# A change to a kernel

A Trainium2 kernel in raw Bass. Each change is traced through the code before it is run; then its result is given, and at the end why.

## The inputs

From the reference program:

~~~python
D_MODEL = 1024
BATCH = 1
SEQ = 1024
DEPTH = 1
N_MEM = 256
GDN_HEADS = 4
GDN_HEAD_DIM = 128
GDN_CONV = 4
GDN_CHUNK = 64
SWA_HEADS = 8
SWA_HEAD_DIM = 64
DILATED_BRANCHES = ((128, 1), (512, 4), (2048, 16))
SWA_BLOCK = 128
MEM_HEADS = 4
MEM_HEAD_DIM = D_MODEL // MEM_HEADS
D_FF = 2816
EPS = 1e-6
GDN_W = GDN_HEADS * GDN_HEAD_DIM
SWA_W = SWA_HEADS * SWA_HEAD_DIM
MIX_W = GDN_W + SWA_W
IN_SIZES = (GDN_W, GDN_W, GDN_W, GDN_W, GDN_HEADS, GDN_HEADS, SWA_W, SWA_W, SWA_W)
IN_COLS = sum(IN_SIZES)
IN_SPLITS = tuple(int(c) for c in np.cumsum(IN_SIZES)[:-1])
kernel_name = "hybrid_gdn_dilated_alibi_macaron_sandwich"
_drawn_inputs = setup_inputs
def setup_inputs(seed: int = 0) -> dict:
    key = jax.random.key(seed)
    ks = iter(jax.random.split(key, 40))
    nrm = lambda shape, fan_in: jax.random.normal(next(ks), shape, jnp.float32) * (fan_in ** -0.5)
    gain = lambda n: 1.0 + 0.05 * jax.random.normal(next(ks), (DEPTH, n), jnp.float32)
    x = jax.random.normal(next(ks), (BATCH, SEQ, D_MODEL), jnp.float32)
    mem = jax.random.normal(next(ks), (BATCH, N_MEM, D_MODEL), jnp.float32)
    a_log = jnp.log(jax.random.uniform(next(ks), (DEPTH, GDN_HEADS), jnp.float32, 1.0, 16.0))
    dt = jnp.exp(jax.random.uniform(next(ks), (DEPTH, GDN_HEADS), jnp.float32,
                                    np.log(1e-3), np.log(1e-1)))
    dt_bias = dt + jnp.log(-jnp.expm1(-dt))
    return {
        "x": x,
        "mem": mem,
        "ffn1_pre_g": gain(D_MODEL),
        "ffn1_w_gate": nrm((DEPTH, D_MODEL, D_FF), D_MODEL),
        "ffn1_w_up": nrm((DEPTH, D_MODEL, D_FF), D_MODEL),
        "ffn1_w_down": nrm((DEPTH, D_FF, D_MODEL), D_FF),
        "ffn1_post_g": gain(D_MODEL),
        "mix_pre_g": gain(D_MODEL),
        "w_in": nrm((DEPTH, D_MODEL, IN_COLS), D_MODEL),
        "gdn_conv_w": nrm((DEPTH, GDN_CONV, 3 * GDN_W), GDN_CONV),
        "gdn_a_log": a_log,
        "gdn_dt_bias": dt_bias,
        "gdn_norm_g": gain(GDN_HEAD_DIM),
        "w_out": nrm((DEPTH, MIX_W, D_MODEL), MIX_W),
        "mix_post_g": gain(D_MODEL),
        "mem_pre_g": gain(D_MODEL),
        "mem_kv_g": gain(D_MODEL),
        "mem_wq": nrm((DEPTH, D_MODEL, D_MODEL), D_MODEL),
        "mem_wk": nrm((DEPTH, D_MODEL, D_MODEL), D_MODEL),
        "mem_wv": nrm((DEPTH, D_MODEL, D_MODEL), D_MODEL),
        "mem_wo": nrm((DEPTH, D_MODEL, D_MODEL), D_MODEL),
        "mem_post_g": gain(D_MODEL),
        "ffn2_pre_g": gain(D_MODEL),
        "ffn2_w_gate": nrm((DEPTH, D_MODEL, D_FF), D_MODEL),
        "ffn2_w_up": nrm((DEPTH, D_MODEL, D_FF), D_MODEL),
        "ffn2_w_down": nrm((DEPTH, D_FF, D_MODEL), D_FF),
        "ffn2_post_g": gain(D_MODEL),
    }
def setup_inputs(seed=0):
    import zlib
    import numpy as np
    out = dict(_drawn_inputs(seed))
    spreads = {}
    factors = {'ffn2_pre_g': 2.937, 'ffn2_post_g': 4.208}
    for name, (base, spread) in spreads.items():
        noise = np.random.default_rng([zlib.crc32(name.encode()), seed]).standard_normal(out[name].shape)
        drawn = base * np.exp(spread * noise) if base else spread * noise
        out[name] = __import__('jax').numpy.asarray(drawn.astype(out[name].dtype))
    for name, factor in factors.items():
        out[name] = (out[name] * factor).astype(out[name].dtype)
    return out
~~~

## The kernel

This version passes the check below. Parts that the changes do not touch are left out, as marked.

~~~python
from contextlib import ExitStack
import math
import concourse.bass as bass
from concourse import mybir
F32 = mybir.dt.float32
F32R = mybir.dt.float32r
I32 = mybir.dt.int32
ACT = mybir.ActivationFunctionType
ALU = mybir.AluOpType
AXX = mybir.AxisListType.X
P = 128
D = 1024
S = 1024
NMEM = 256
KT = D // P
TOK = 512
HALVES = S // TOK
# ... lines 18 to 23 stand in the diff
GW = GH * GD
AB0 = 4 * GW
# ... lines 26 to 34 left out
def up_parts(nb):
    return [("c", 2 * nb, 1, "ad")]
def dn_parts(c):
    return [("r", CH[c] // 2, TT, "adad" if c == 0 else "dddd")] * 2
N_FF = F0[-1] + CH[-1]
PAIRS = N_FF // 2
WIDE_PARTS = [("w", PAIRS, TT, "adad")]
# ... lines 42 to 47 left out
def ffn_stages(f, h, c0, c1):
    for c in range(c0, c1):
# ... lines 50 to 56 stand in the diff
STAGES += list(ffn_stages(1, 0, 0, 2))
STAGES += [("out1", ROW_PARTS), ("up102a", up_parts(4)), ("q1", [("c", KT, 1, "ad")]), ("up102b", up_parts(2)),
           ("dn102", dn_parts(2)), ("o1", ROW_PARTS), ("up103", up_parts(CH[3])), ("dn103", dn_parts(3))]
STAGES += list(ffn_stages(1, 1, 0, 4))
START = {}
DONE = []
# ... lines 63 to 70 left out
        START[name] = len(DONE)
        for kind, n, tiles, engines in parts:
# ... lines 73 to 115 left out
PRE_GAIN = (4, 0, 0, 1, 1, 2, 3, 2, 3)
POST_GAIN = ("ffn1_post_g", "ffn1_post_g", "mix_post_g", "mem_post_g", "mix_post_g", "mem_post_g",
# ... lines 118 to 129 stand in the diff
N_CONST = 7 + 3 * (1 + len(LEVELS))
N_SMALL = 10
UNITS = AH * TT
# ... lines 133 to 148 stand in the diff
    t = [("idle", 0, 0), ("ab", 0, 0), ("ab", 1, 0), ("idle", 0, 0), ("idle", 0, 0), ("ab", 2, 0)]
    for l in range(TT):
        if h and l == 2:
            t += [("idle", 0, 0)] * 2
# ... lines 153 to 171 left out
def hybrid_layer(nc, t):
    ctx = ExitStack()
    with ctx:
        cursor = [16512]
        def at(name, shape, off, dt=F32):
            return nc.alloc_sbuf_tensor_at(name, shape, dt, offset=off)
# ... lines 178 to 186 left out
        K = 1024
        sm = small("sm", [P, 28, 16])
        assert cursor[0] <= 18432
        XB = 18432
# ... lines 191 to 193 left out
        HA = WL + 12 * K
        HC = HA + 32 * K
        OT = HC + 32 * K
        CZ = OT + 16 * K
# ... lines 198 to 205 left out
        km_ring = at("km_ring", [P, 2, 2, NMEM], XB + 12 * K)
        k_asis = at("k_asis", [P, 2, 2, TOK], XB, F32R)
        q_asis = at("q_asis", [P, 2, 2, TOK], XB + 8 * K, F32R)
        w_raw = at("w_raw", [P, RING, D], WR)
        w_hi = at("w_hi", [P, RING, D], WH, F32R)
# ... lines 211 to 216 stand in the diff
        sg = at("sg", [P, 2, TOK], HC + 24 * K)
        prod = at("prod", [P, 2, TOK], HC + 28 * K)
        res_hc = at("res_hc", [P, TT, D], HC)
        x_half1 = at("x_half1", [P, TT, D], HC)
        act_out = at("act_out", [P, 2, 2, TOK], HC + 16 * K, F32R)
        act_in = at("act_in", [P, 4, 2, 2, TOK], HC, F32R)
        combo = [(at("s1_hi", [P, TT, TOK], HC, F32R), at("s1_lo", [P, TT, TOK], HC + 8 * K, F32R)),
# ... lines 224 to 231 stand in the diff
        part = at("part", [P, 4, TOK], HC + 24 * K)
        oT = at("oT", [P, TT, D], OT)
        res_cz = at("res_cz", [P, TT, D], CZ)
        memx = at("memx", [P, TT, D], CZ)
        km_made = at("km_made", [P, KT, NMEM], OT)
# ... lines 237 to 243 left out
        stage_of = (at("stage0", [P, 8, TOK], OT), at("stage1", [P, 8, TOK], AR))
        qm = (at("qm0", [P, KT, TOK], OT), at("qm1", [P, KT, TOK], CZ))
        km_all = at("km1", [P, KT, NMEM], CZ + 16 * K)
        lc = at("lc", [P, 4, BW], CZ)
# ... lines 248 to 253 stand in the diff
        junk_c = at("junk_c", [P, D], HC + 4 * K)
        ident = small("ident", [P, P])
# ... lines 256 to 259 left out
        g_pre = small("g_pre", [P, 5, KT])
# ... lines 261 to 282 left out
        km_dram = scratch("km_dram", (P, KT, NMEM))
        vm_dram = scratch("vm_dram", (2, P, 2, D), F32R)
        bias_dram = scratch("bias_dram", (AH, P, BW))
        stat_dram = scratch("stat_dram", (AH // 2, 2, TOK, 4))
        RES = (oT, oT, res_hc, oT, res_cz, res_cz, oT, res_cz)
# ... lines 288 to 297 stand in the diff
        def norm_steps(r, q):
            nt = PRE_TILES[q] if q is not None else TT
            steps = [REST] * LEAD.get(q, 0)
# ... lines 301 to 309 left out
        act_stored = [sem("act_stored0"), sem("act_stored1")]
        act_landed = [sem("act_landed0"), sem("act_landed1")]
        whole_ok = sem("whole_ok")
        summed_ok = sem("summed_ok")
        combo_hi = sem("combo_hi")
        combo_lo = sem("combo_lo")
        st_landed = sem("st_landed")
        st_sums = sem("st_sums")
        st_hi = sem("st_hi")
# ... lines 319 to 329 left out
        w_lo_ok = sem("w_lo_ok")
        pe_done = sem("pe_done")
        acc_act = sem("acc_act")
        acc_dve = sem("acc_dve")
        act_hi_ok = sem("act_hi_ok")
        act_lo_ok = sem("act_lo_ok")
# ... lines 336 to 342 left out
        pre_lo = sem("pre_lo")
# ... lines 344 to 352 left out
        kv_made = sem("kv_made")
# ... lines 354 to 438 left out
        def st_source(q):
            t, i = q // 7, q % 7
            return (st_block(t, 0, 0), st_t[:, 0, :], st_t[:, 1, :], st_block(t, 0, 1),
                    st_block(t, 1, 0), st_block(t, 1, 1), st_block(t, 0, 1))[i]
        def st_moving(i, k):
# ... lines 444 to 447 left out
            hi, lo = combo[{1: 0, 2: 1, 4: 2, 5: 3}[i]]
# ... lines 449 to 452 left out
        def by_act(tile, what):
            return 5 * tile + ("p1", "p5", "u2", "gate0", "gate1").index(what) + 1
# ... lines 455 to 461 stand in the diff
        def qk_slot(h, n, part):
            return (stage_r, arena_r)[h][:, STAGING[h][2 * (n % 2) + part], :]
# ... lines 464 to 473 left out
        def _(sp):
            g = [0]
            def load(view, src):
                i = g[0]
                g[0] += 1
                if i >= RING:
                    sp.wait_ge(w_lo_ok, i - RING + 1)
                sp.dma_start(view(w_raw, i), src).then_inc(w_landed[i % RING], 16)
            def up(f, c, j0, j1):
                gate, upw = (t["ffn1_w_gate"], t["ffn1_w_up"]) if f == 0 else (t["ffn2_w_gate"], t["ffn2_w_up"])
                for j in range(j0, j1):
                    load(cview, wcols(gate, (F0[c] + j) * P))
                    load(cview, wcols(upw, (F0[c] + j) * P))
# ... lines 487 to 492 left out
            def act_store(h, tile, slot):
                sp.dma_start(act_dram[h][tile].bitcast(F32), act_out[:, slot].bitcast(F32)).then_inc(act_stored[slot], 16)
            def up_store(h, j, b):
                sp.wait_ge(act_lo_ok, b + 1)
                act_store(h, j, b % 2)
            def st_load(tile):
                slot = tile % 2
                if tile:
                    sp.wait_ge(st_landed, 32 * tile)
                for up_, w in enumerate((t["ffn1_w_gate"], t["ffn1_w_up"])):
                    sp.dma_start(st_raw[:, slot, up_, :].rearrange("p (k n) -> p k n", k=KT),
                                 wcols(w, (SJ0 + tile) * P)).then_inc(st_landed, 16)
            def st_store(tile):
                for h in range(HALVES):
                    sp.wait_ge(act_lo_ok, act_of(tile, h))
                    act_store(h, SJ0 + tile, h)
            n_act = [0]
            def act_load(h, j, user):
                m = n_act[0]
                n_act[0] += 1
                if user is not None:
                    sp.wait_ge(pe_done, DONE[user])
                if m >= 2:
                    sp.wait_ge(act_landed[m % 2], 32 * (m // 2))
                for k in range(2):
                    sp.dma_start(act_in[:, m % 4, k].bitcast(F32), act_dram[h][2 * j + k].bitcast(F32)).then_inc(act_landed[m % 2], 16)
# ... lines 519 to 532 left out
            for k in range(2):
                sp.dma_start(memx[:, k, :], t["mem"][0][k * P:(k + 1) * P, :]).then_inc(mem_in[k], 16)
            load(cview, wcols(t["mem_wk"], 0))
            load(cview, wcols(t["mem_wk"], P))
# ... lines 537 to 553 stand in the diff
                st_store(tile - 2)
# ... lines 555 to 557 left out
            sp.wait_ge(st_lo, 7 * (NST - 1))
            wide_rows(0, 0)
            st_store(NST - 2)
            sp.wait_ge(st_lo, NQ)
            wide_rows(0, 1)
            sp.wait_ge(st_pe, NQ - 5)
            act_load(0, 0, None)
            act_load(0, 1, None)
            wide_rows(1, 0)
# ... lines 567 to 596 stand in the diff
                if m:
# ... lines 598 to 622 left out
        def _(pool):
# ... lines 624 to 628 left out
            def finish():
                if job[0] is not None:
                    for _ in job[0]:
                        pass
                job[0] = None
# ... lines 634 to 865 left out
            def chain(*jobs):
                for j in jobs:
                    yield from j
# ... lines 869 to 873 left out
            pool.dma_start(g_pre[:, 0, :], t["ffn1_pre_g"][0].rearrange("(k p) -> p k", p=P)).then_inc(gain_in[1], 16)
# ... lines 875 to 883 left out
            na, nd = EVC[BANK[START["vm"]] - 1]
            pool.wait_ge(acc_act, na)
            pool.wait_ge(acc_dve, nd)
            pool.dma_start(km_dram, km_made[:]).then_inc(kv_made, 16)
            for _ in norm(None, 2):
# ... lines 889 to 906 stand in the diff
                pass
# ... lines 908 to 929 left out
            pool.wait_ge(pe_done, DONE[START["gdn1"] - 1])
# ... lines 931 to 1003 left out
        def _(pe):
# ... lines 1005 to 1010 left out
            def finish():
                if job[0] is not None:
                    for _ in job[0]:
                        pass
                job[0] = None
            def chain(*jobs):
                for j in jobs:
                    yield from j
# ... lines 1019 to 1041 left out
            def cgran(op, sub, n=TOK, m=P):
                i = g[0]
                g[0] += 1
                xh, xl = op
                hi, lo = cview(w_hi, i), cview(w_lo, i)
                pe.wait_ge(w_lo_ok, i + 1)
                bank_free(BANK[i])
                out = A[BANK[i] % NBANK][0:m, 0:n]
                q, fresh[0] = fresh[0], None
                for k in range(KT):
                    if q is not None:
                        pe.wait_ge(pre_lo, q * KT + k + 1)
                    pe.matmul(out, hi[:, k, 0:m], xh[:, k, 0:n], start=(k == 0), stop=False)
                    pe.matmul(out, hi[:, k, 0:m], xl[:, k, 0:n], start=False, stop=False)
                    done = pe.matmul(out, lo[:, k, 0:m], xh[:, k, 0:n], start=False, stop=(k == KT - 1))
                    if k == KT - 1:
                        done.then_inc(pe_done, 1)
                    if k in KCUT[sub]:
                        tick()
            def rgroup(op, n, tiles, subs, act0=None, mix0=None):
                xh, xl = op
                for j in range(n):
# ... lines 1064 to 1066 left out
                    hi, lo = rview(w_hi, i), rview(w_lo, i)
# ... lines 1068 to 1072 left out
                    for tt in range(tiles):
# ... lines 1074 to 1077 left out
                        for k in range(2):
                            kk = 2 * j + k
# ... lines 1080 to 1082 left out
                        if j == n - 1 or tt == tiles - 1:
                            done.then_inc(pe_done, 1)
# ... lines 1085 to 1088 left out
            def up(op, nb, sub):
                for _ in range(2 * nb):
                    cgran(op, sub)
                blk[0] += nb
            def strassen():
                for n in range(3):
                    bank_free(BANK[LAST_UP] + 1 + n)
                for q in range(NQ):
                    tile, i = q // 7, q % 7
                    pe.wait_ge(st_lo, q + 1)
                    if q == 1:
                        pe.wait_ge(combo_lo, 4 * TT)
# ... lines 1101 to 1108 left out
                    elif i == 4:
                        pe.wait_ge(st_copied, by_act(tile, "u2"))
# ... lines 1111 to 1117 stand in the diff
                        xh, xl = st_moving(i, k)
                        pe.matmul(out, hi[:, ws], xh, start=(opens and k == 0), stop=False, skip_group_check=not opens)
                        pe.matmul(out, hi[:, ws], xl, start=False, stop=False, skip_group_check=not opens)
                        done = pe.matmul(out, lo[:, ws], xh, start=False, stop=(k == TT - 1), skip_group_check=not opens)
                    done.then_inc(st_pe, 1)
                blk[0] += 2 * NST
            def wide(sub):
                first = g[0]
                for j in range(PAIRS):
                    for ch in range(2):
                        i = g[0]
                        g[0] += 1
                        hi, lo = rview(w_hi, i), rview(w_lo, i)
                        pe.wait_ge(w_lo_ok, i + 1)
                        if ch == 0:
                            pe.wait_ge(act_landed[j % 2], 32 * (j // 2 + 1))
                        if j == 0 and ch == 0:
                            pe.wait_ge(st_added, by_dve(NST - 1, "up0"))
                            pe.wait_ge(st_copied, by_act(NST - 1, "gate1"))
                        for tt in range(TT):
                            out = (SB[tt] if ch else A[(BANK[i] + tt) % NBANK])[:]
                            ts = slice(tt * P, (tt + 1) * P)
                            for k in range(2):
                                kk = 2 * j + k
# ... lines 1142 to 1145 left out
                            if j == PAIRS - 1 or tt == TT - 1:
                                done.then_inc(pe_done, 1)
# ... lines 1148 to 1150 left out
            def long_rows(subs, n0):
                for j in range(PAIRS):
# ... lines 1153 to 1155 left out
                    hi, lo = rview(w_hi, i), rview(w_lo, i)
                    pe.wait_ge(w_lo_ok, i + 1)
                    pe.wait_ge(act_landed[m % 2], 32 * (m // 2 + 1))
                    for tt in range(TT):
# ... lines 1160 to 1163 left out
                        for k in range(2):
                            kk = 2 * j + k
# ... lines 1166 to 1169 left out
                        if j == PAIRS - 1 or tt == TT - 1:
                            done.then_inc(pe_done, 1)
# ... lines 1172 to 1192 left out
            def idle(n):
                for _ in range(n):
                    yield
            def norm_stats(r, q):
                yield from idle(norm_ticks(r, q))
            def norm(r, q):
                yield from norm_stats(r, q)
                if q is not None:
                    yield from norm_turn(q)
            def norm_turn(q):
                nt = PRE_TILES[q]
# ... lines 1204 to 1209 stand in the diff
                        pe.wait_ge(pre_lo, q * KT + k - 3)
                    for tt in range(nt):
                        tr = pe.transpose(PRE_BANKS[q][k % len(PRE_BANKS[q])][:, tt * P:(tt + 1) * P],
                                          XN[q][:, tt, k * P:(k + 1) * P], ident[:])
                    tr.then_inc(pre_tr, 1)
                    if k % 2:
                        yield
# ... lines 1217 to 1478 left out
            def ffn(f, op, c0, c1, sub, sub_dn=2):
                for c in range(c0, c1):
                    up(op, CH[c], sub)
                    dn(c, sub_dn)
            pe.wait_ge(mask_st, N_IDENT)
# ... lines 1484 to 1498 stand in the diff
            job[0] = bias_job()
# ... lines 1500 to 1506 stand in the diff
            pe.wait_ge(mask_st, N_CONST)
            job[0] = mixer(0)
            z_in(ha, 3)
            qk_in(ha, 3)
            kv_in(ha, 3)
# ... lines 1512 to 1570 left out
            for tt in range(TT):
# ... lines 1572 to 1574 left out
                for kk in range(4):
                    hi, lo = rview(w_hi, i + kk // 2)[:, kk % 2, :], rview(w_lo, i + kk // 2)[:, kk % 2, :]
# ... lines 1577 to 1583 left out
        def _(act):
# ... lines 1585 to 1592 left out
            def finish():
                if job[0] is not None:
                    for _ in job[0]:
                        pass
                job[0] = None
            def chain(*jobs):
                for j in jobs:
                    yield from j
# ... lines 1601 to 1634 left out
            def copy_out(n, val, dst, cols=TOK):
                if EV[n][0] == "a":
                    act.wait_ge(pe_done, val)
                    act.activation(dst, A[n % NBANK][:, 0:cols], ACT.Copy).then_inc(acc_act, 1)
# ... lines 1639 to 1647 left out
            def rgroup(n, tiles, subs, dst_of, before=None, high=None):
                for j in range(n):
# ... lines 1650 to 1655 left out
                    def some(s, i=i, cut=cut):
                        for tt in cut[s]:
                            if before and EV[BANK[i] + tt][0] == "a":
                                before(tt)
                            if high:
                                act.wait_ge(pe_done, TILE0[i] + tt + 1)
                                act.activation(dst_of(tt), A[(BANK[i] + tt) % NBANK][:], ACT.Copy).then_inc(high, 1)
# ... lines 1663 to 1669 left out
            def st_split(q):
# ... lines 1671 to 1674 left out
                    act.wait_ge(st_sums, 4 * tile + TURN_OF_T[i])
# ... lines 1676 to 1686 stand in the diff
                if tile:
                    act.wait_ge(st_added, by_dve(tile - 1, "prod1"))
                act.activation(part[:, G1, :], st_bank(tile, 0)[:], ACT.Silu).then_inc(st_copied, 1)
# ... lines 1690 to 1696 stand in the diff
                    if i == 0 and tile:
                        st_last_gate(tile - 1)
                        st_act_hi_of(tile - 1, 0)
                    elif i == 1:
# ... lines 1701 to 1703 left out
                        act.activation(part[:, P1C, :], st_bank(tile, 0)[:], ACT.Copy).then_inc(st_copied, 1)
                        if tile:
                            st_act_hi_of(tile - 1, 1)
                    elif i == 2:
                        act.wait_ge(st_pe, 7 * tile + 2)
                        if tile:
                            act.wait_ge(act_lo_ok, act_of(tile - 1, 1))
                        act.activation(part[:, P5C, :], st_bank(tile, 1)[:], ACT.Copy).then_inc(st_copied, 1)
                    elif i == 3:
                        act.wait_ge(st_pe, 7 * tile + 3)
                        act.activation(part[:, U2C, :], st_bank(tile, 0)[:], ACT.Copy).then_inc(st_copied, 1)
# ... lines 1715 to 1725 left out
                st_last_gate(NST - 1)
                st_act_hi_of(NST - 1, 0)
                st_act_hi_of(NST - 1, 1)
# ... lines 1729 to 1741 stand in the diff
                    for ch in range(2):
                        i = section(sub)
                        if j == PAIRS - 1:
                            def out(i=i, ch=ch):
                                for tt in (0, 2):
                                    act.wait_ge(pe_done, TILE0[i] + tt + 1)
                                    bank = SB[tt] if ch else A[(BANK[i] + tt) % NBANK]
                                    act.activation(oT[:, tt, ch * TOK:(ch + 1) * TOK], bank[:], ACT.Copy).then_inc(acc_act, 1)
# ... lines 1750 to 1754 left out
            def up_out(h, j0, j1, sub):
                for j in range(j0, j1):
# ... lines 1757 to 1759 left out
                    def gate(i=i, b=b):
                        act.wait_ge(pe_done, DONE[i])
# ... lines 1762 to 1767 left out
                    def hi(i=i, b=b):
                        act.wait_ge(acc_dve, EV[BANK[i]][1])
                        uses = b // 2
                        if uses:
                            act.wait_ge(act_stored[b % 2], 16 * uses)
                        act.activation(act_out[:, b % 2, 0, :], prod[:, b % 2, :], ACT.Copy).then_inc(act_hi_ok, 1)
                    pend[1] = hi
            def up(j0, j1, sub):
                for j in range(j0, j1):
                    b = blk[0]
                    blk[0] += 1
                    i = section(sub)
                    def gate(i=i, b=b):
                        act.wait_ge(pe_done, DONE[i])
                        if b >= 2:
                            act.wait_ge(acc_dve, EV[up_turn[b - 2]][1])
                        act.activation(sg[:, b % 2, :], A[BANK[i] % NBANK][:], ACT.Silu).then_inc(acc_act, 1)
                    pend[0] = gate
                    i = section(sub)
                    up_turn.append(BANK[i])
                    def hi(i=i, b=b, j=j):
                        act.wait_ge(acc_dve, EV[BANK[i]][1])
                        act.activation(act_hi[:, j, :], prod[:, b % 2, :], ACT.Copy).then_inc(act_hi_ok, 1)
                    pend[1] = hi
# ... lines 1792 to 1825 left out
            def qk_blocks(h, n0, n1, sub):
                for n in range(n0, n1):
                    i = section(sub)
                    def hi(i=i, n=n):
# ... lines 1830 to 1838 left out
            def norm_stats(r, q):
# ... lines 1840 to 1873 left out
            def norm(r, q):
                yield from norm_stats(r, q)
                if q is not None:
                    yield from norm_turn(q)
            def idle(n):
                for _ in range(n):
                    yield
            def norm_turn(q):
# ... lines 1882 to 1887 stand in the diff
                        yield
# ... lines 1889 to 1891 left out
            def mixer(h):
                def chunk(l, k):
# ... lines 1894 to 1907 left out
                    elif k == 3:
                        act.wait_ge(delta["U_psum"], n + 1)
                        act.activation(arena[:, U_, :], SB[0][:], ACT.Copy).then_inc(delta["U_sbuf"], 1)
# ... lines 1911 to 1918 left out
                    elif k == LEVEL0 + 12:
                        act.wait_ge(delta["vnew_psum"], n + 1)
                        act.activation(arena[:, VNEW, :], SB[1][:], ACT.Copy).then_inc(delta["vnew_sbuf"], 1)
# ... lines 1922 to 1949 left out
                for what, l, k in MIXER[h]:
# ... lines 1951 to 1986 left out
                    elif what == "conv":
# ... lines 1988 to 1991 left out
                        else:
# ... lines 1993 to 1995 left out
                            act.activation(hb[0][:, 4:8, :], qbT, ACT.Copy).then_inc(delta["mix_hi"], 1)
                    yield
            def memory(h):
# ... lines 1999 to 2007 left out
                for u in range(18):
                    n = h * 16 + u
                    if u < 16:
# ... lines 2011 to 2015 left out
                        act.activation(mpt[:, (u // TT) % 2, :, (u % TT) * P:(u % TT + 1) * P],
                                       B[2][:, 0:NMEM].rearrange("p (c q) -> p c q", c=2),
                                       ACT.Copy).then_inc(memo["pT_hi"], 1)
                    hd, d = u // TT - 1, u % TT
                    if hd >= 0 and d < 2:
# ... lines 2021 to 2023 left out
                        act.activation(dst[:, 2 * hd + d, :], B[3][:], ACT.Copy).then_inc(memo["out_hi"], 1)
                    yield
            act.dma_start(g_pre[:, 4, :], t["mem_kv_g"][0].rearrange("(k p) -> p k", p=P)).then_inc(gain_in[0], 16)
# ... lines 2027 to 2031 left out
            act.wait_ge(gain_in[0], 16)
# ... lines 2033 to 2046 stand in the diff
            act.activation(neg_a[:], neg_a[:], ACT.Exp).then_inc(neg_rdy, 1)
            job[0] = bias_job()
            wide(2)
# ... lines 2050 to 2056 stand in the diff
            z_in(3)
            qk_in(0, 3)
# ... lines 2059 to 2126 left out
        def _(dve):
# ... lines 2128 to 2140 left out
            def finish():
                if job[0] is not None:
                    for _ in job[0]:
                        pass
                job[0] = None
            def chain(*jobs):
                for j in jobs:
                    yield from j
            def split(j, now=False):
# ... lines 2150 to 2152 left out
                if j in (START["gdn0"] + 12, START["gdn1"] + 12):
                    dve.tensor_tensor(cview(w_hi, j)[:, :, 8:16], cview(w_raw, j)[:, :, 0:8],
                                      cview(w_hi, j)[:, :, 0:8].bitcast(F32), ALU.subtract).then_inc(w_lo_ok, 1)
                else:
                    dve.tensor_tensor(w_lo[:, j % RING, :], w_raw[:, j % RING, :], w_hi[:, j % RING, :].bitcast(F32),
                                      ALU.subtract).then_inc(w_lo_ok, 1)
# ... lines 2159 to 2165 left out
            def section(sub, between=None):
# ... lines 2167 to 2171 left out
                    first()
# ... lines 2173 to 2179 stand in the diff
                if second:
                    second()
# ... lines 2182 to 2186 left out
            def copy_out(n, val, dst, cols=TOK):
                if EV[n][0] == "d":
                    dve.wait_ge(pe_done, val)
# ... lines 2190 to 2199 left out
            def rgroup(n, tiles, subs, put):
                for j in range(n):
                    sub = subs[j] if isinstance(subs, tuple) else subs
                    if j < n - 1:
                        section(sub)
                        continue
                    cut = CUTS[tiles, sub]
                    i = g[0]
                    def some(s, i=i, cut=cut):
                        for tt in cut[s]:
                            put(tt, BANK[i] + tt, TILE0[i] + tt + 1)
                    section(sub, some)
                    pend[0] = lambda s=sub - 1, some=some: some(s)
            def rows_to(res, n, sub, tiles=TT):
                for ch in range(2):
# ... lines 2215 to 2221 stand in the diff
                b11, b12, b21, b22 = (st_block(tile, up_, k1) for k1 in range(2) for up_ in range(2))
                first, second, out = {1: (b12, b11, st_t[:, 0, :]), 2: (b22, st_t[:, 0, :], st_t[:, 1, :]),
# ... lines 2224 to 2239 left out
            def st_act_lo_of(tile, h):
                dve.wait_ge(act_hi_ok, act_of(tile, h))
                dve.tensor_tensor(act_out[:, h, 1, :], part[:, (U2C, P5C)[h], :], act_out[:, h, 0, :].bitcast(F32),
                                  ALU.subtract).then_inc(act_lo_ok, 1)
            def st_add(tile, which, bank, done, copied):
                dve.wait_ge(st_pe, 7 * tile + done)
                dve.wait_ge(st_copied, by_act(tile, copied))
                dve.tensor_tensor(part[:, which, :], st_bank(tile, bank)[:], part[:, which, :], ALU.add).then_inc(st_added, 1)
            def strassen():
# ... lines 2249 to 2278 left out
                st_act_lo_of(NST - 1, 0)
                st_prod_of(NST - 1, 1)
# ... lines 2281 to 2296 stand in the diff
                    dve.tensor_tensor(s3, a11, a21, ALU.subtract).then_inc(summed_ok, 1)
                    dve.wait_ge(summed_ok, 4 * k + 2)
# ... lines 2299 to 2307 stand in the diff
                for j in range(PAIRS):
                    for ch in range(2):
                        i = section(sub)
                        if j == PAIRS - 1:
                            def out(i=i, ch=ch):
                                for tt in (1, 3):
                                    dve.wait_ge(pe_done, TILE0[i] + tt + 1)
# ... lines 2315 to 2324 left out
            def up_out(j0, j1, sub):
                for j in range(j0, j1):
                    b = blk[0]
                    blk[0] += 1
                    gi = section(sub)
                    i = section(sub)
                    def mul(i=i, gi=gi, b=b):
                        dve.wait_ge(acc_act, EV[BANK[gi]][1])
                        dve.wait_ge(pe_done, DONE[i])
                        if b >= 2:
                            dve.wait_ge(act_hi_ok, b - 1)
                        dve.tensor_tensor(prod[:, b % 2, :], A[BANK[i] % NBANK][:], sg[:, b % 2, :], ALU.mult).then_inc(acc_dve, 1)
                    def lo(b=b):
                        dve.wait_ge(act_hi_ok, b + 1)
                        dve.tensor_tensor(act_out[:, b % 2, 1, :], prod[:, b % 2, :], act_out[:, b % 2, 0, :].bitcast(F32),
                                          ALU.subtract).then_inc(act_lo_ok, 1)
                    pend[0] = mul
                    pend[1] = lo
            def up(j0, j1, sub):
                for j in range(j0, j1):
                    b = blk[0]
                    blk[0] += 1
                    gi = section(sub)
                    i = section(sub)
                    def mul(i=i, gi=gi, b=b):
                        dve.wait_ge(acc_act, EV[BANK[gi]][1])
                        dve.wait_ge(pe_done, DONE[i])
                        if b >= 2:
                            dve.wait_ge(act_hi_ok, b - 1)
                        dve.tensor_tensor(prod[:, b % 2, :], A[BANK[i] % NBANK][:], sg[:, b % 2, :], ALU.mult).then_inc(acc_dve, 1)
                    def lo(j=j, b=b):
                        dve.wait_ge(act_hi_ok, b + 1)
                        dve.tensor_tensor(act_lo[:, j, :], prod[:, b % 2, :], act_hi[:, j, :].bitcast(F32),
                                          ALU.subtract).then_inc(act_lo_ok, 1)
                    pend[0] = mul
                    pend[1] = lo
# ... lines 2361 to 2406 left out
            def qk_blocks(h, n0, n1, sub):
                for n in range(n0, n1):
                    i = section(sub)
                    def lo(i=i, n=n):
# ... lines 2411 to 2424 left out
            def norm_stats(r, q):
# ... lines 2426 to 2449 left out
            def norm(r, q):
                yield from norm_stats(r, q)
                if q is not None:
                    yield from norm_turn(q)
            def idle(n):
                for _ in range(n):
                    yield
            def norm_turn(q):
                w = PRE_TILES[q] * P
                for k in range(KT):
                    dve.wait_ge(pre_hi, q * KT + k + 1)
                    dve.scalar_tensor_tensor(out=OPER[q][1][:, k, 0:w], in0=PRE_BANKS[q][k % len(PRE_BANKS[q])][:, 0:w],
                                             scalar=g_pre[:, PRE_GAIN[q], k:k + 1],
                                             in1=OPER[q][0][:, k, 0:w].bitcast(F32),
                                             op0=ALU.mult, op1=ALU.subtract).then_inc(pre_lo, 1)
                    if k % 2:
                        yield
# ... lines 2467 to 2744 left out
            for _ in first:
# ... lines 2746 to 2752 stand in the diff
                n_vm[0] += 1
                cs = slice(ch * TOK, (ch + 1) * TOK)
                dve.wait_ge(vm_hi_ok, n_vm[0])
                dve.tensor_tensor(vm_made[1][:, tt, cs], A[turn % NBANK][:], vm_made[0][:, tt, cs].bitcast(F32),
# ... lines 2757 to 2766 stand in the diff
            dve.wait_ge(mask_st, N_CONST)
            job[0] = bias_job()
            wide(2)
# ... lines 2770 to 2776 stand in the diff
            z_in(3)
# ... lines 2778 to 2879 left out
~~~

## The check

Each version is built for the chip and then run in the instruction-level simulator with its race detector on. The run must end, and the outputs must be finite and agree with the reference within bounds. A version can fail by a data race, a semaphore race, a deadlock, NaN or inf, wrong values, a read of memory that it has not written, or a refusal by the build. The simulator fills memory that was never written with NaN and refuses most reads of bytes that still belong to an earlier tile. The race detector takes semaphore waits and drains, with what follows from them, as order. Queue order serves between TensorE's matmuls and transposes, except in the row-tile case below; on another engine it does not order a compute instruction's write after an earlier compute instruction's read, whatever the distance. It also counts as data races, when nothing orders them, two engines on one PSUM bank and 32-partition quadrant, reads included; two matmuls from different row tiles of one tiling mode into one bank and quadrant; and two Pool instructions in which different Q7 cores both read or both write the same 16 partitions, the cores being counted from each operand's start partition. A wait on an engine's compute instruction covers its earlier compute instructions. Most reads of SBUF or PSUM bytes last written under another tensor's name are refused, padding included.

## Change 1, to the kernel above

~~~diff
--- before.py
+++ after.py
@@ -18,6 +18,7 @@
 TT = TOK // P
 CH = (6, 6, 6, 4)
 F0 = (0, 6, 12, 18)
+C0 = 4
 EPS = 1e-6
 GH, GD = 4, 128
 AH, AD = 8, 64
@@ -50,7 +51,7 @@
         yield f"up{f}{h}{c}", up_parts(CH[c])
         yield f"dn{f}{h}{c}", dn_parts(c)
 STAGES = [("km", [("c", KT, 1, "ad")]), ("vm", [("r", 4, 2, "d")] * 2)]
-STAGES += [("up000", up_parts(CH[0])), ("dn00", WIDE_PARTS), ("up010", up_parts(CH[0]))]
+STAGES += [("up000", up_parts(C0)), ("dn00", WIDE_PARTS), ("up010", up_parts(C0))]
 STAGES += [("gdn0", GDN_PARTS), ("z0", Z_PARTS), ("qk0", QK_PARTS), ("kv0", KV_PARTS), ("dn01", LONG_PARTS)]
 STAGES += [("out0", ROW_PARTS), ("gdn1", GDN_PARTS), ("q0", [("c", KT, 1, "ad")]), ("qk1", QK_PARTS), ("z1", Z_PARTS),
            ("o0", ROW_PARTS), ("kv1", KV_PARTS)]
@@ -118,12 +119,12 @@
              "ffn2_post_g", "ffn2_post_g")
 POST_C = (0.5, 0.5, 1.0, 1.0, 1.0, 1.0, 0.5, 0.5)
 POST_FROM = ("dn00", "dn01", "out0", "o0", "out1", "o1", "dn103", "dn113")
-SJ0 = CH[0]
-UP1 = CH[0] + HALVES * (N_FF - CH[0])
+SJ0 = C0
+UP1 = C0 + HALVES * (N_FF - C0)
 NST = N_FF - SJ0
 NQ = 7 * NST
 TURN_OF_T = {1: 1, 2: 2, 4: 3, 6: 4}
-LAST_UP = START["up000"] + 2 * CH[0] - 1
+LAST_UP = START["up000"] + 2 * C0 - 1
 HELD = (LAST_UP + 1, LAST_UP + 2)
 DN01_SUB = ((3,) * 6 + (4,) * 5, (4,) * PAIRS)
 N_IDENT = 4
@@ -133,16 +134,16 @@
 LB = 2 * P
 BW = TOK + LB
 BIAS_TICKS = 8
-COMBINE_LEAD = 4
-COMBINE_TICKS = 6
+TURN_LEAD = 3
+COMBINE_TICKS = 5
 KV_STORES = 5
 MEMO_TICKS = 19
 CHUNK_TICKS = 18
 LEVEL0 = 4
 Q0_SUB = (3,) * 8
-SLACK = {2: 2, 3: 4, 4: 1, 5: 8, 6: 1, 7: 4, 8: 4}
+SLACK = {3: 4, 4: 1, 5: 8, 6: 1, 7: 4, 8: 4}
 BETWEEN = {2: 1, 4: 1, 5: 2, 8: 2}
-LEAD = {2: 2}
+LEAD = {}
 REST = 99
 O0_SUB = (2, 2, 2, 3)
 def mixer_ticks(h):
@@ -211,6 +212,7 @@
         w_lo = at("w_lo", [P, RING, D], WL, F32R)
         ha = (at("ha_hi", [P, KT, TOK], HA, F32R), at("ha_lo", [P, KT, TOK], HA + 16 * K, F32R))
         hb = (at("hb_hi", [P, KT, TOK], AR, F32R), at("hb_lo", [P, KT, TOK], AR + 16 * K, F32R))
+        hm = (at("hm_hi", [P, KT, NMEM], HC + 16 * K, F32R), at("hm_lo", [P, KT, NMEM], HC + 24 * K, F32R))
         hc = (at("hc_hi", [P, KT, TOK], HC, F32R), at("hc_lo", [P, KT, TOK], HC + 16 * K, F32R))
         act_hi = at("act_hi", [P, 6, TOK], HC, F32R)
         act_lo = at("act_lo", [P, 6, TOK], HC + 12 * K, F32R)
@@ -224,8 +226,8 @@
                  (at("s2_hi", [P, TT, TOK], XB, F32R), at("s2_lo", [P, TT, TOK], XB + 8 * K, F32R)),
                  (at("s3_hi", [P, TT, TOK], CZ, F32R), at("s3_lo", [P, TT, TOK], CZ + 8 * K, F32R)),
                  (at("s4_hi", [P, TT, TOK], CZ + 16 * K, F32R), at("s4_lo", [P, TT, TOK], CZ + 24 * K, F32R))]
-        whole = at("whole", [P, 4, TOK], OT)
-        summed = at("summed", [P, 4, TOK], OT + 8 * K)
+        whole = (at("whole0", [P, KT, TOK], CZ + 16 * K), at("whole1", [P, KT, TOK], XB))
+        summed = at("summed", [P, 2, 4, TOK], OT)
         st_raw = at("st_raw", [P, 2, 2, D], WR)
         st_t = at("st_t", [P, 2, TOK], WR + 16 * K)
         st_w = at("st_w", [P, 4, 2, TOK], WR + 20 * K, F32R)
@@ -248,6 +250,7 @@
         fg_end = at("fg_end", [P, TT, D], AR)
         grow_z = at("grow_z", [P, D], CZ + 16 * K)
         junk_z = at("junk_z", [P, D], CZ + 20 * K)
+        junk_m = at("junk_m", [P, D], CZ)
         grow_a = at("grow_a", [P, D], AR + 20 * K)
         junk_a = at("junk_a", [P, D], AR + 24 * K)
         grow_c = at("grow_c", [P, D], HC)
@@ -288,10 +291,10 @@
         R_OF_Q = {3: 0, 4: 1, 5: 2, 6: 3, 7: 4, 8: 5}
         HALF_OF_R = (0, 1, 0, 0, 1, 1, 0, 1)
         XN = (memx, xbuf, x_half1, oT, oT, oT, oT, res_cz, res_cz)
-        OPER = (hb, ha, hb, ha, ha, hc, ha, hb, hb)
+        OPER = (hm, ha, hb, ha, ha, hc, ha, hb, hb)
         GROW = (grow_z, grow_z, grow_a, grow_c, grow_z, grow_z, grow_z, grow_z)
         JUNK_POST = (junk_z, junk_z, junk_a, junk_c, junk_z, junk_z, junk_z, junk_z)
-        JUNK_PRE = (junk_z, junk_z, junk_z, junk_z, junk_z, junk_a, junk_c, junk_z, junk_z)
+        JUNK_PRE = (junk_z, junk_m, junk_m, junk_z, junk_z, junk_a, junk_c, junk_z, junk_z)
         PRE_BANKS = [A[0:1] + SB + A[1:]] + [SB] * 8
         def x_turn(r, q):
             return r + 3 if r is not None else q
@@ -455,7 +458,7 @@
         def by_dve(tile, what):
             return 5 * tile + ("gate0", "up1", "up0", "prod0", "prod1").index(what) + 1
         def act_of(tile, h):
-            return CH[0] + 2 * tile + h + 1
+            return C0 + 2 * tile + h + 1
         def km_of(h, hd):
             return km_all[:, 2 * hd:2 * hd + 2, :] if h else km_ring[:, hd % 2, :, :]
         STAGING = ((4, 5, 6, 0), (1, 3, 7, 8))
@@ -537,17 +540,18 @@
             for j in range(2, KT):
                 load(cview, wcols(t["mem_wk"], j * P))
             rows(t["mem_wv"], 0, 4)
-            for j in range(CH[0]):
+            for j in range(C0):
                 up(0, 0, j, j + 1)
                 if j >= 3:
                     up_store(0, j - 3, j - 3)
+            sp.wait_ge(w_lo_ok, LAST_UP)
+            st_load(0)
+            for j in range(C0 - 3, C0 - 1):
+                up_store(0, j, j)
             sp.wait_ge(w_lo_ok, LAST_UP + 1)
-            st_load(0)
-            for j in range(3, 5):
-                up_store(0, j, j)
-            sp.wait_ge(pe_done, DONE[LAST_UP])
+            sp.wait_ge(pe_done, DONE[LAST_UP - 2])
             st_load(1)
-            up_store(0, 5, 5)
+            up_store(0, C0 - 1, C0 - 1)
             for tile in range(2, NST):
                 sp.wait_ge(st_lo, 7 * (tile - 1))
                 st_load(tile)
@@ -567,30 +571,30 @@
             st_store(NST - 1)
             wide_rows(1, 1)
             for slot in range(2):
-                sp.wait_ge(act_stored[slot], 16 * (CH[0] // 2 + NST))
+                sp.wait_ge(act_stored[slot], 16 * (C0 // 2 + NST))
             act_load(0, 2, None)
             for j in range(2, PAIRS):
                 wide_rows(j, 0)
                 if j + 1 < PAIRS:
                     act_load(0, j + 1, g0 + 2 * (j - 3) + 1 if j >= 3 else None)
                 wide_rows(j, 1)
-            for j in range(CH[0]):
+            for j in range(C0):
                 up(0, 0, j, j + 1)
                 if j >= 3:
                     up_store(1, j - 3, UP1 + j - 3)
             cols(t["w_in"], 0, 3)
-            up_store(1, 3, UP1 + 3)
+            up_store(1, C0 - 3, UP1 + C0 - 3)
             cols(t["w_in"], 3 * P, 2)
-            up_store(1, 4, UP1 + 4)
+            up_store(1, C0 - 2, UP1 + C0 - 2)
             cols(t["w_in"], 5 * P, 2)
-            up_store(1, 5, UP1 + 5)
+            up_store(1, C0 - 1, UP1 + C0 - 1)
             cols(t["w_in"], 7 * P, 5)
             load(lambda b, i: cview(b, i)[:, :, 0:8], wcols(t["w_in"], AB0, 8))
             z_in()
             qk_in()
             kv_in()
             for slot in range(2):
-                sp.wait_ge(act_stored[slot], 16 * (CH[0] + NST))
+                sp.wait_ge(act_stored[slot], 16 * (C0 + NST))
             g0 = g[0]
             for m in range(2 * PAIRS):
                 load(rview, wrows(t["ffn1_w_down"], 2 * (m % PAIRS) * P, m // PAIRS * TOK))
@@ -889,18 +893,11 @@
                 pass
             for ch in range(2):
                 cs = slice(ch * TOK, (ch + 1) * TOK)
+                pool.wait_ge(kv_made, 16)
                 pool.wait_ge(vm_hi_ok, 2 * ch + 2)
                 pool.wait_ge(acc_dve, EVC[BANK[START["vm"] + 4 * ch] + 1][1])
                 for part in range(2):
                     pool.dma_start(vm_dram[part][:, :, cs], vm_made[part][:, :, cs]).then_inc(kv_made, 16)
-            pool.wait_ge(pre_lo, 3 * KT)
-            pool.wait_ge(kv_made, 16 * KV_STORES)
-            for k in range(TT):
-                if k:
-                    pool.wait_ge(summed_ok, 4 * k)
-                for a, (op, kk) in enumerate(((ha, k), (ha, TT + k), (hb, k), (hb, TT + k))):
-                    pool.tensor_tensor(whole[:, a, :], op[0][:, kk, :].bitcast(F32), op[1][:, kk, :].bitcast(F32),
-                                       ALU.add).then_inc(whole_ok, 1)
             level_masks()
             small_loads()
             for _ in bias_job():
@@ -1111,7 +1108,7 @@
                     elif i == 6:
                         pe.wait_ge(st_added, by_dve(tile, "up1"))
                     out = st_bank(tile, (0, 1, 0, 2, 0, 1, 0)[i])[:]
-                    hi, lo = st_w[:, q % 4, 0, :], st_w[:, q % 4, 1, :]
+                    hi, lo = st_w[:, (q + 1) % 4, 0, :], st_w[:, (q + 1) % 4, 1, :]
                     opens = i in (0, 1, 3)
                     for k in range(TT):
                         ws = slice(k * P, (k + 1) * P)
@@ -1204,6 +1201,8 @@
                 for k in range(KT):
                     if k == 0:
                         pe.wait_ge(pre_xn, PRE_BASE[q] + nt)
+                        if q == 2:
+                            pe.wait_ge(pre_lo, 2 * KT)
                         if q == 6:
                             pe.wait_ge(delta["out_sbuf"], TT + 2)
                     elif k >= len(PRE_BANKS[q]):
@@ -1484,15 +1483,13 @@
             for _ in norm(None, 0):
                 pass
             ready(0)
-            job[0] = chain(norm(None, 1), idle(2), norm_stats(None, 2))
+            job[0] = chain(norm(None, 1), idle(2), norm_stats(None, 2), idle(TURN_LEAD), norm_turn(2))
             for _ in range(KT):
-                cgran(hb, 1, NMEM)
+                cgran(hm, 1, NMEM)
             for _ in range(2):
-                rgroup(hb, 4, 2, 2)
-            finish()
+                rgroup(hm, 4, 2, 2)
             ready(1)
-            job[0] = norm_turn(2)
-            up(ha, CH[0], 3)
+            up(ha, C0, 3)
             finish()
             pe.wait_ge(pre_lo, 3 * KT)
             strassen()
@@ -1500,7 +1497,7 @@
             wide(2)
             finish()
             job[0] = norm(0, 3)
-            up(hb, CH[0], 2)
+            up(hb, C0, 2)
             finish()
             ready(3)
             gdn_in(ha, 2)
@@ -1676,11 +1673,11 @@
                 if q >= 4:
                     act.wait_ge(st_pe, q - 3)
                 else:
-                    act.wait_ge(pe_done, DONE[LAST_UP if q == 1 else LAST_UP - 1])
-                act.activation(st_w[:, q % 4, 0, :], st_source(q), ACT.Copy).then_inc(st_hi, 1)
+                    act.wait_ge(pe_done, DONE[LAST_UP - 2 + min(q, 2)])
+                act.activation(st_w[:, (q + 1) % 4, 0, :], st_source(q), ACT.Copy).then_inc(st_hi, 1)
             def st_act_hi_of(tile, h):
                 act.wait_ge(st_added, by_dve(tile, ("prod0", "prod1")[h]))
-                act.wait_ge(act_stored[h], 16 * (CH[0] // 2 + tile))
+                act.wait_ge(act_stored[h], 16 * (C0 // 2 + tile))
                 act.activation(act_out[:, h, 0, :], part[:, (U2C, P5C)[h], :], ACT.Copy).then_inc(act_hi_ok, 1)
             def st_last_gate(tile):
                 act.wait_ge(st_pe, 7 * tile + 7)
@@ -1690,7 +1687,7 @@
             def strassen():
                 st_split(1)
                 flush()
-                act.wait_ge(act_lo_ok, CH[0])
+                act.wait_ge(act_lo_ok, C0)
                 st_split(2)
                 for q in range(NQ):
                     tile, i = q // 7, q % 7
@@ -1729,13 +1726,12 @@
                 blk[0] += 2 * NST
                 up_turn.extend([None] * (2 * NST))
             def combine_job():
-                yield from idle(COMBINE_LEAD)
                 for k in range(TT):
                     yield
                     yield
+                    act.wait_ge(summed_ok, 4 * k + 4)
                     for a in range(4):
-                        act.wait_ge(summed_ok, 4 * k + a + 1)
-                        act.activation(combo[a][0][:, k, :], summed[:, a, :], ACT.Copy).then_inc(combo_hi, 1)
+                        act.activation(combo[a][0][:, k, :], summed[:, k % 2, a, :], ACT.Copy).then_inc(combo_hi, 1)
                     yield from idle(COMBINE_TICKS - 2)
             def wide(sub):
                 for j in range(PAIRS):
@@ -1882,6 +1878,9 @@
                 w = PRE_TILES[q] * P
                 for k in range(KT):
                     act.wait_ge(pre_tr, q * KT + k + 1)
+                    if q in (1, 2):
+                        act.activation(whole[q - 1][:, k, :], PRE_BANKS[q][k % len(PRE_BANKS[q])][:], ACT.Copy,
+                                       scale=g_pre[:, PRE_GAIN[q], k:k + 1]).then_inc(whole_ok, 1)
                     act.activation(OPER[q][0][:, k, 0:w], PRE_BANKS[q][k % len(PRE_BANKS[q])][:, 0:w], ACT.Copy,
                                    scale=g_pre[:, PRE_GAIN[q], k:k + 1]).then_inc(pre_hi, 1)
                     if k % 2:
@@ -2033,14 +2032,12 @@
             for _ in first:
                 pass
             act.wait_ge(gain_in[1], 16)
-            job[0] = chain(norm(None, 1), idle(2), norm_stats(None, 2))
+            job[0] = chain(norm(None, 1), idle(2), norm_stats(None, 2), idle(TURN_LEAD), norm_turn(2), combine_job())
             cplain(KT, 1, lambda j: km_made[:, j, :], NMEM)
             for ch in range(2):
                 rgroup(4, 2, 2, lambda tt, ch=ch: vm_made[0][:, tt, ch * TOK:(ch + 1) * TOK], high=vm_hi_ok)
-            finish()
-            job[0] = chain(norm_turn(2), combine_job())
             flush()
-            up_out(0, 0, CH[0], 3)
+            up_out(0, 0, C0, 3)
             finish()
             strassen()
             act.wait_ge(const_in, 16 * N_SMALL)
@@ -2050,7 +2047,7 @@
             finish()
             flush()
             job[0] = norm(0, 3)
-            up_out(1, 0, CH[0], 2)
+            up_out(1, 0, C0, 2)
             finish()
             gdn_in(0, 2)
             job[0] = mixer(0)
@@ -2173,7 +2170,7 @@
                 split(i + 2)
                 if i == LAST_UP:
                     dve.wait_ge(st_landed, 32)
-                    dve.wait_ge(pe_done, DONE[LAST_UP - 2])
+                    dve.wait_ge(pe_done, DONE[LAST_UP - 1])
                     st_split(0)
                     st_sum(1)
                     st_sum(2)
@@ -2215,7 +2212,7 @@
                     rgroup(n, tiles, sub, lambda tt, turn, val, ch=ch: copy_out(turn, val, res[:, tt, ch * TOK:(ch + 1) * TOK]))
             def st_split(q):
                 dve.wait_ge(st_hi, q + 1)
-                dve.tensor_tensor(st_w[:, q % 4, 1, :], st_source(q), st_w[:, q % 4, 0, :].bitcast(F32),
+                dve.tensor_tensor(st_w[:, (q + 1) % 4, 1, :], st_source(q), st_w[:, (q + 1) % 4, 0, :].bitcast(F32),
                                   ALU.subtract).then_inc(st_lo, 1)
             def st_sum(q):
                 tile, i = q // 7, q % 7
@@ -2281,16 +2278,14 @@
                 st_act_lo_of(NST - 1, 1)
                 blk[0] += 2 * NST
             def combine_job():
-                yield from idle(COMBINE_LEAD)
                 for k in range(TT):
                     yield
-                    dve.wait_ge(whole_ok, 4 * k + 4)
-                    if k:
-                        dve.wait_ge(combo_lo, 4 * k)
-                    else:
-                        dve.wait_ge(kv_made, 16 * KV_STORES)
-                    a11, a12, a21, a22 = (whole[:, a, :] for a in range(4))
-                    s1, s2, s3, s4 = (summed[:, a, :] for a in range(4))
+                    dve.wait_ge(whole_ok, KT + TT + k + 1)
+                    dve.wait_ge(kv_made, 16 * (KV_STORES if k else 1))
+                    if k >= 2:
+                        dve.wait_ge(combo_lo, 4 * (k - 1))
+                    a11, a12, a21, a22 = (whole[h][:, kk, :] for h in range(HALVES) for kk in (k, TT + k))
+                    s1, s2, s3, s4 = (summed[:, k % 2, a, :] for a in range(4))
                     dve.tensor_tensor(s1, a21, a22, ALU.add).then_inc(summed_ok, 1)
                     dve.wait_ge(summed_ok, 4 * k + 1)
                     dve.tensor_tensor(s2, s1, a11, ALU.subtract).then_inc(summed_ok, 1)
@@ -2299,9 +2294,11 @@
                     dve.tensor_tensor(s4, a12, s2, ALU.subtract).then_inc(summed_ok, 1)
                     yield
                     yield
+                    if k == 0:
+                        dve.wait_ge(kv_made, 16 * KV_STORES)
                     for a in range(4):
                         dve.wait_ge(combo_hi, 4 * k + a + 1)
-                        dve.tensor_tensor(combo[a][1][:, k, :], summed[:, a, :], combo[a][0][:, k, :].bitcast(F32),
+                        dve.tensor_tensor(combo[a][1][:, k, :], summed[:, k % 2, a, :], combo[a][0][:, k, :].bitcast(F32),
                                           ALU.subtract).then_inc(combo_lo, 1)
                     yield from idle(COMBINE_TICKS - 3)
             def wide(sub):
@@ -2746,7 +2743,7 @@
                 pass
             split(1)
             dve.wait_ge(gain_in[1], 16)
-            job[0] = chain(norm(None, 1), idle(2), norm_stats(None, 2))
+            job[0] = chain(norm(None, 1), idle(2), norm_stats(None, 2), idle(TURN_LEAD), norm_turn(2), combine_job())
             cplain(KT, 1, lambda j: km_made[:, j, :], NMEM)
             n_vm = [0]
             def vm_put(tt, turn, val, ch):
@@ -2757,10 +2754,8 @@
                                   ALU.subtract).then_inc(acc_dve, 1)
             for ch in range(2):
                 rgroup(4, 2, 2, lambda tt, turn, val, ch=ch: vm_put(tt, turn, val, ch))
-            finish()
-            job[0] = chain(norm_turn(2), combine_job())
             flush()
-            up_out(0, CH[0], 3)
+            up_out(0, C0, 3)
             finish()
             strassen()
             dve.wait_ge(const_in, 16 * N_SMALL)
@@ -2770,7 +2765,7 @@
             finish()
             flush()
             job[0] = norm(0, 3)
-            up_out(0, CH[0], 2)
+            up_out(0, C0, 2)
             finish()
             gdn_in(0, 2)
             job[0] = mixer(0)
~~~

### Trace

**Step 1. Hunks in order.**
- `C0 = 4` replaces `CH[0]` (6) for stages `up000`/`up010`, `SJ0`, `UP1`, `NST`, `LAST_UP`.
- `COMBINE_LEAD` goes, `COMBINE_TICKS` 5, `TURN_LEAD` 3, `SLACK[2]` and `LEAD[2]` removed.
- `hm` at HC+16K..32K is the operand of pass 0, in place of `hb`.
- `whole` becomes two tiles (CZ+16K, XB), `summed` doubles to 16K at OT, `junk_m` is at CZ.
- `act_of` uses C0. SP: new store indices, new waits before `st_load(0)` and `st_load(1)`.
- Pool: `kv_made` 16 wait before the V stores; the loop making `whole` and its three waits go.
- PE, ACT, DVE: `st_w` slot `(q + 1) % 4`; turn 2 and the combine join the first job; PE gets a `pre_lo` wait at q == 2; ACT writes `whole`; DVE has new combine waits.

**Step 2. Granules and weight ring.** `km` has 8 granules and `vm` 8, so `up000` is 16..23 and LAST_UP = 23 (was 27). `HA = WL + 12 * K`, with a ring slot of 4K, fits RING = 3. The ring addresses are not printed; WH = WR+12K and WL = WR+24K agree with the st offsets. Then `st_raw` tile slot 0 covers w_raw[0], w_raw[1]; slot 1 covers w_raw[2], w_hi[0]; `st_t` is w_hi[1]; `st_w` slots 0..3 are w_hi[2], w_lo[0], w_lo[1], w_lo[2].
- `st_load(0)` overwrites raw of 21 and 22. `sp.wait_ge(w_lo_ok, LAST_UP)` = 23 means granule 22 is split.
- `st_load(1)` overwrites raw of 23 (`w_lo_ok` 24) and w_hi[0] of 21 (`DONE[LAST_UP - 2]`).
- DVE writes `st_t` over w_hi[1] of 22, after `DONE[LAST_UP - 1]`.
- ACT q=0: slot 1, granule 21, DONE[21]. q=1: slot 2, DONE[22]. q=2: slot 3, DONE[23]. q=3: slot 0, w_hi[2] of 23, min gives DONE[23]. q≥4 waits `st_pe` q-3, the previous user of its slot.
Writer, splitter and reader all use the new index.

**Step 3. Leaving the ring.** NST = 18, NQ = 126. Granule 24 loads WR..4K after `st_lo` 119, when tile 16 (slot 0) is finished; 25 and 26 load after `st_lo` 126. Split 24's low half reuses slot 1, last q = 124 = NQ-2; split 25's reuses slot 2, last q = 125 = NQ-1. The old numbering gave granules 28 and 29 the same distances: slot 2 q=110 of 112, slot 3 q=111. Does split 24's high half, now on the second half of tile 17's `st_raw`, come after the last read there? A wait of `st_pe` NQ-1 would imply `st_lo` NQ-1. The held-split lines are left out, so this stays undecided.

**Step 4. Stores and block numbers.** SP's loop stores block 0 at j=3, then 1, 2 and 3: all four. Slot counts: 4/2 = 2 each, plus 18 for tiles = 20; block UP1 = 4+36 = 40 is even, and ACT's `uses = b // 2` = 20 agrees. The last wait, C0+NST = 22, is 2+18+2. `blk` reaches 40 through `blk[0] += 2 * NST`. `act_load(0, 0)` and `(0, 1)` read blocks 0..3, whose stores ACT awaited before tile 0 (`act_stored[h]`, 16*2). `act_load(0, 2)` reads tiles 4 and 5, now made in the Strassen part, but it stands after the wait of 16*20 on both slots. `st_pe` NQ-5 = 121 covers tile 17, i=1, the last reader of s1 under `act_in` slots 0 and 1.

**Step 5. Can SP and DVE block each other at LAST_UP?** DVE's section 23 needs `st_landed` 32. SP issues it after `w_lo_ok` 23, given by split(22) in section 20; before it stands only `up_store(0, 0, 0)`, needing block 0's low half, due several sections earlier. `st_load(1)` follows stores of 1 and 2 and is first needed for tile 1. There is no cycle.

**Step 6. `hm`.** `sg`, `prod`, `act_out` lie over it. ACT's gate write waits `pe_done` of an up000 granule and `prod` likewise; PE matmuls complete in program order, so the V matmuls have read `hm`. `x_half1` ends at HC+16K. `hb` is now free during K and V, so turn 2 may write it early.

**Step 7. Turns 1 and 2 on SB.** For q=2, k<4 has no ring wait of its own. `pe.wait_ge(pre_lo, 2 * KT)` orders PE after DVE's reads of turn 1's banks, as the `pre_xn` wait before it already does. ACT reads each bank twice and `pre_hi` follows both, so DVE's read does not share the bank. The first `up` granule takes `pre_lo` 9..16, which later increments leave valid.

**Step 8. `whole`.** Copy with a per-partition scale from PSUM into SBUF is legal on ACT. whole1 lands on `xbuf`: ACT's write follows `pre_tr` of turn 2, hence PE's turn 1 transposes of it. whole0 lies on old `junk_z`, used before pass 0's transposes. DVE's wait KT+TT+k+1 covers whole1[TT+k], and whole0 entirely. Then s2_hi[k], s2_lo[k] fall exactly on whole1[k], whole1[4+k], and s4 likewise on whole0; ACT waits `summed_ok` 4k+4, after all four sums. For k=0 the bytes XB..2K are replaced, while k=1 reads XB+2K; at k=3 the last pair goes. No stale name is read.

**Step 9. `summed` and `kv_made`.** k=0 writes OT..8K over `km_made` after `kv_made` 16; Pool issues V stores only after that value, so no other increment can meet it. k=1 takes OT+8K after 80. k=2 reuses half 0 after `combo_lo` 4, k=3 after 8, and each low write waited ACT's high one. The place of `vm_made` is left out; the 80 wait before low writes fits OT+8K and CZ+8K, clear of `junk_m` and whole0. `junk_m` covers `memx` tile 0, whose transposes ACT and DVE awaited in turn 0.

**Step 10. Could DVE wait for 80 inside the V sections, before the `acc_dve` Pool needs?** Ticks: 8 + 16 + 24 = 48; turns 4+4, idles 5, combine 20 leave 15 for both statistics. With that fill the combine starts at tick 28, in `up000`, past `flush()`. The tick function is unprinted; the statistics would have to be almost empty for a cycle.

**Step 11. Pool's removed waits** (`pre_lo` 24, `kv_made` 80, `summed_ok`). `level_masks` and `small_loads` now start earlier; their targets are left out. Old `bias_job` could not rely on those waits for `lc` over s3, which PE reads through the whole Strassen part, so it must hold others.

**Step 12. Shorter `up010`.** It gives 16 ticks instead of 24; all three engines call `finish()` for the remainder. The printed norm turn depends on nothing pending there.

**Step 13. Weighing.** No printed line fails. The riskiest new access is s2/s4 overwriting `whole` in place, closed by `act.wait_ge(summed_ok, 4 * k + 4)`; the hidden held split and `vm_made` address leave some chance of a data race. A pass is expected.

Verdict before the run: it passes the check (chance of passing: 77 in 100).

### Result

The version passed the check.

## Why change 1 passed

A near version failed with a data race:

~~~text
RaceCondition: Single-core race (core 0)
READ(act_out_78) without proper synchronization with prior op WRITE(act_out_78) which is Activation instruction #399, but this READ is only synchronized with Activation instructions through #398. The current op is SDMA packets on HWDGE queue of SP (qSPDynamicHW) engines 0,1,2,3,4,5,6,7,8,9,10,11,12,13,14,15 (#154 on engine 0).
Prior Instruction I-16996 : ACT Activation wait:S[act_stored0]>=320 out=[dt.float32r@act_out_78_set:[[2048, 128], [1, 512]]] in=[dt.float32@prod_75_set:[[1024, 128], [1, 512]], 0, 1, 0] func=ActivationFunctionType.Copy  update:S[act_hi_ok]++1
[cut]
~~~

From that version to this one:

~~~diff
--- before.py
+++ after.py
@@ -121,5 +121,5 @@
 POST_FROM = ("dn00", "dn01", "out0", "o0", "out1", "o1", "dn103", "dn113")
 SJ0 = C0
-UP1 = C0 + HALVES * (N_FF - CH[0])
+UP1 = C0 + HALVES * (N_FF - C0)
 NST = N_FF - SJ0
 NQ = 7 * NST
~~~

The easiest thing to break here is the global block count that ties SP's stores to the `act_out` writes. `up000` makes 4 blocks and the Strassen part 2*18 = 36, ending at `act_of(17, 1)` = 40, so the first `up010` block is b = 40. `UP1 = C0 + HALVES * (N_FF - C0)` gives 4 + 2*18 = 40, and `sp.wait_ge(act_lo_ok, b + 1)` then waits for 41: both halves of that block are written.

The near version kept `CH[0]` in that line: 4 + 2*16 = 36. Its first `up010` store waited for 37, a count already reached inside the Strassen part. SP could then read slot 0 before ACT wrote it.

The message fits. The unordered prior instruction waits `act_stored0` >= 320 = 16*20, which is `uses = b // 2` for b = 40, reads `prod` and increments `act_hi_ok`. The SP read is synchronized only one Activation instruction short of it. The rule comes from the code and the message: a wait covers a write only when its value counts that write or something ordered after it, as DVE's low half, which waits `act_hi_ok`, is here. A DMA that starts early would likely send stale activations to `act_dram` on a chip too (not run).

The other re-use, `summed` in two halves of which the first lies over `km_made`, is held by `dve.wait_ge(kv_made, 16 * (KV_STORES if k else 1))` and `dve.wait_ge(combo_lo, 4 * (k - 1))`.

The trace in hindsight. The forecast was right. Step 4 decided it: it recounts 2 + 18 = 20 stores per slot, `UP1` = 40 and `blk` reaching 40, the equality the near version broke. It did not spell out SP's wait of 41. Steps 3, 9, 10 and 11 rested partly on left-out lines: the held split of granule 24, the address of `vm_made`, the length of the statistics, the targets of `level_masks` and `small_loads`, and the waits of `bias_job`. The pass settles those doubts for the simulator only.

To carry over. When a change moves blocks from one stage to another, recompute every base index used in a store's semaphore wait from the producers' running count: a base that is too small makes a wait that can be met too early, and the store races with the write unless another wait orders the two.
